# A change to a kernel

A Trainium2 kernel in raw Bass. Each change is traced through the code before it is run; then its result is given, and at the end why.

## The inputs

From the reference program:

~~~python
D_MODEL = 1024
BATCH = 1
SEQ = 512
DEPTH = 1
DEC_BATCH = 1
DEC_SEQ = 32
PAST_LEN = 256
CHUNK = 64
EPS = 1e-6
MLA_HEADS = 8
Q_LORA = 256
KV_LORA = 128
NOPE_DIM = 64
ROPE_DIM = 32
V_DIM = 64
ROPE_THETA = 10000.0
QBLK = 128
GLA_HEADS = 4
GLA_DK = 128
GLA_DV = 256
GATE_RANK = 16
GATE_TEMP = 16.0
GLA_BLOCK = 16
N_GROUPS = 4
EXPERTS_PER_GROUP = 8
N_EXPERTS = 32
TOP_K = 2
EXPERT_FF = 512
ROUTE_BLOCK = 128
IN_SPLITS = (Q_LORA, KV_LORA, ROPE_DIM, GLA_HEADS * GLA_DK, GLA_HEADS * GLA_DK, GLA_HEADS * GLA_DV, GATE_RANK, GLA_HEADS * GLA_DV, D_MODEL, D_MODEL)
IN_COLS = Q_LORA + KV_LORA + ROPE_DIM + 2 * GLA_HEADS * GLA_DK + 2 * GLA_HEADS * GLA_DV + GATE_RANK + 2 * D_MODEL
kernel_name = "streaming_mla_gla_hier_moe"
~~~

The reference program's inputs, by name, type and shape:

~~~text
x_prompt: float32 [1, 512, 1024]
x_sample: float32 [1, 32, 1024]
cache_ckv: float32 [1, 1, 256, 128]
cache_krope: float32 [1, 1, 256, 32]
state_gla: float32 [1, 1, 4, 128, 256]
w_in: float32 [1, 1024, 5552]
g_norm_mix: float32 [1, 1024]
g_qnorm: float32 [1, 256]
w_uq: float32 [1, 256, 768]
g_kvnorm: float32 [1, 128]
w_ukv: float32 [1, 128, 1024]
w_gate2: float32 [1, 16, 512]
b_gate2: float32 [1, 512]
g_gla_norm: float32 [1, 256]
w_branch_a: float32 [1, 512, 1024]
w_branch_b: float32 [1, 1024, 1024]
w_out: float32 [1, 1024, 1024]
g_norm_ffn: float32 [1, 1024]
w_router_group: float32 [1, 1024, 4]
b_router_group: float32 [1, 4]
w_router_expert: float32 [1, 1024, 32]
b_router_expert: float32 [1, 32]
w_exp_gate: float32 [1, 32, 1024, 512]
w_exp_up: float32 [1, 32, 1024, 512]
w_exp_down: float32 [1, 32, 512, 1024]
g_norm_final: float32 [1024]
~~~

## The kernel

This version passes the check below. Parts that the changes do not touch are left out, as marked.

~~~python
from contextlib import ExitStack
import numpy as np
import concourse.bass as bass
from concourse import mybir
ALU = mybir.AluOpType
ACT = mybir.ActivationFunctionType
AX = mybir.AxisListType
F32 = mybir.dt.float32
F32R = mybir.dt.float32r
BF16 = mybir.dt.bfloat16
U32 = mybir.dt.uint32
I32 = mybir.dt.int32
P = 128
D = 1024
SEQ, DEC, PAST = 512, 32, 256
TOK = SEQ + DEC
HALF = TOK // 2
NT = 5
# ... lines 19 to 21 left out
HEADS, Q_LORA, KV_LORA, NOPE, ROPE, VD = 8, 256, 128, 64, 32, 64
QK = NOPE + ROPE
ATT_SCALE = float(1.0 / np.sqrt(QK))
GH, DK, DV, RANK = 4, 128, 256, 16
# ... lines 26 to 30 left out
NBLK = NE + NOVER
PAIRS = NE // 2
NSETS = 3
# ... lines 34 to 44 left out
CONST_AT = {}
# ... lines 46 to 52 left out
def shape_constants():
    c = np.zeros((P, NCONST), np.float32)
    def put(name, a):
        at, n = CONST_AT[name]
# ... lines 57 to 72 left out
    put("base", np.arange(NE) * float(SLOTS))
    put("steps", np.arange(1, 9) * float(SLOTS))
# ... lines 75 to 80 left out
    put("blk_start", np.arange(1, NBLK) * float(SLOTS))
    put("tok_p", (r[:, None] + 1) * valid)
    put("tok_i", np.arange(NT) * float(P) * valid)
    put("half", (r[:, None] >= SLOTS) - 4.0)
    return c
EARLY_GR = 4
# ... lines 87 to 101 stand in the diff
WT = weight_tiles()
# ... lines 103 to 123 stand in the diff
LAST_OUT = {}
for _o, (_k, _j, _w) in enumerate(OUT):
    if _w is not None:
# ... lines 127 to 133 stand in the diff
    return DEC, SEQ, SEQ, PAST + DEC
def split_columns(n):
    return 4 * P if WT[n][0] == "wa" else D
class Steps:
    def __init__(self, eng, sem):
        self.eng, self.sem, self.n = eng, sem, 0
# ... lines 140 to 144 left out
def hT_high(nc, act, i, hTf_ready, hT_hi, hT_f, hT_hi_ready):
    act.wait_ge(hTf_ready, i + 1)
    nc.scalar.copy(hT_hi[:, :, i * P:i * P + ROWS[i]], hT_f[i][:, :, 0:ROWS[i]]).then_inc(hT_hi_ready, 1)
# ... lines 148 to 162 left out
def _build(nc, t, ctx):
    def sem(name):
        return ctx.enter_context(nc.semaphore(name))
    def flat(name):
        return t[name].rearrange("a b c -> (a b) c")
    BASE = 16512
    class Region:
        def __init__(self, at):
            self.at = at
        def __call__(self, name, shape, dt=F32, after=None):
            n = 1
            for s in shape[1:]:
                n *= s
            size = n * mybir.dt.size(dt)
            h = nc.alloc_sbuf_tensor_at(name, shape, dt, offset=self.at)
            self.at += (size + 31) // 32 * 32
            return h
    R = Region(BASE)
    X = R("x_rows", [P, NT, D])
    cst = R("cst", [P, NCONST])
    mean256 = R("mean256", [P, P])
    mean128 = R("mean128", [P, P])
    ones = R("ones", [P, P])
    eps_col = R("eps_col", [P, 1])
    qlow = R("qlow", [1, P], BF16)
    khigh = R("khigh", [1, P], BF16)
    g_mix = R("g_mix", [P, KD])
    g_q = R("g_q", [P, 2])
    g_kv = R("g_kv", [P, 1])
# ... lines 192 to 197 stand in the diff
    w_g2 = R("w_g2", [RANK + 1, GH * DK])
    st_x = R("st_x", [P, 6, NT])
    meta = R("meta", [1, NOVER + 1], I32)
    G1 = R("gather_at", [P, NBLK])
    S1 = R("scatter_at", [P, NBLK])
    gidx = R("gidx", [P, 1], U32)
    sidx = [R(f"sidx{n}", [P, 1], U32) for n in range(2)]
    gate = R("gate", [P, 2, NT])
    RING = R.at
    raw = [R(f"raw{n}", [P, D]) for n in range(NRAW)]
    whi = [R(f"whi{n}", [P, D], F32R) for n in range(NHIGH)]
    wlo = [R(f"wlo{n}", [P, D], F32R) for n in range(NSPLIT)]
    HT = R.at
    hT_hi = R("hT_hi", [P, KD, TOK], F32R)
    hT_lo = R("hT_lo", [P, KD, TOK], F32R)
    ARENA = R.at
    LAST = 229344
    A = Region(ARENA)
    oa_hi = A("oa_hi", [P, 4, TOK], F32R)
    oa_lo = A("oa_lo", [P, 4, TOK], F32R)
    glr = A("glr", [RANK + 1, TOK])
    AFTER_OA = A.at
    w_kv = A("w_kv", [P, D])
    ckvA = A("ckvA", [P, KEYS])
    kpeA = A("kpeA", [P, KEYS])
    VALUES = A.at
    V = A("V", [P, 7, HEADS * VD])
# ... lines 225 to 234 stand in the diff
    kr = A("kr", [P, TOK])
# ... lines 236 to 241 stand in the diff
    cqs = Q_("cqs", [P, 2, TOK])
    rq = Q_("rq", [P, TOK])
    S_ = Region(SM)
# ... lines 245 to 284 stand in the diff
    E_ = Region(YT)
# ... lines 286 to 292 stand in the diff
    K_ = Region(RING)
    xsb = K_("xsb", [P, D])
# ... lines 295 to 298 left out
    W_ = Region(K_.at)
    parts = [W_(f"we{n}", [P, 4096]) for n in range(3 * NSETS)]
    we = [parts[1:4], parts[4:7], [parts[0], parts[7], parts[8]]]
    PART = 16384
    assert K_.at + PART >= HT and K_.at + 6 * PART <= YT and K_.at + 7 * PART <= MG and W_.at >= F_.at
    RT = W_.at
    M_ = Region(RING + 4096)
# ... lines 306 to 313 left out
    vacant = M_("vacant", [P, NBLK])
    assert M_.at <= K_.at
# ... lines 316 to 321 stand in the diff
    proj = ctx.enter_context(nc.psum_tensor("proj", [P, 2, 2, 512], F32))
    bank = ctx.enter_context(nc.psum_tensor("bank", [P, 4, 512], F32))
    rows = nc.dram_tensor("token_rows", (TOK, D), F32, kind="Internal").ap()
    ys = nc.dram_tensor("expert_out", (4 * TOK, FF), F32, kind="Internal").ap()
# ... lines 326 to 334 left out
    proj_read = [sem(f"proj_read{n}") for n in range(2)]
# ... lines 336 to 354 left out
    proj_done = sem("proj_done")
# ... lines 356 to 360 left out
    q_ready = sem("q_ready")
    cache_T = sem("cache_T")
# ... lines 363 to 392 left out
    S_ready = sem("S_ready")
# ... lines 394 to 399 left out
    mg_ready = sem("mg_ready")
# ... lines 401 to 446 left out
    y_ready = sem("y_ready")
    y_last = sem("y_last")
# ... lines 449 to 454 stand in the diff
    consts_set = sem("consts_set")
    act_seq, dve_seq = sem("act_seq"), sem("dve_seq")
    def chunk_views(L, c):
# ... lines 458 to 460 left out
        def part(at, n):
            return ex[:, at:at + n]
        late = exq[c % 2]
        return (part(0, n0).rearrange("p (h s l) -> p h s l", h=GH, s=ns),
                part(n0, n1).rearrange("p (h s l) -> p h s l", h=GH, s=ns),
                part(n0 + n1, n1).rearrange("p (h l) -> p h l", h=GH),
                late[:, 0:n1].rearrange("p (h l) -> p h l", h=GH),
                late[:, GH * P:GH * P + GH].rearrange("p (h l) -> p h l", h=GH))
    T_ = Region(RT)
# ... lines 470 to 492 left out
    def _(sp):
        def weight_source(n):
            kind, j = WT[n]
            dst = raw[n % NRAW]
# ... lines 497 to 514 left out
        def load_weights(n):
            if n >= NRAW:
                sp.wait_ge(w_split, n - NRAW + 1)
            for dst, src in weight_source(n):
                sp.dma_start(dst, src).then_inc(w_loaded[n % NRAW], 16)
# ... lines 520 to 531 left out
        for part in range(2):
            sp.dma_start(w_kv[:, part * FF:(part + 1) * FF].rearrange("p (h c) -> p h c", c=NOPE),
                         w_ukv.rearrange("p (h t c) -> p t h c", t=2, c=NOPE)[:, part]).then_inc(kv_loaded, 16)
        sp.dma_start(caches[:, 0, :, :], t["cache_ckv"].rearrange("a b (c p) d -> p (a b c) d", p=P)).then_inc(caches_loaded, 16)
# ... lines 536 to 549 stand in the diff
                sp.dma_start(t["krope_prompt"].rearrange("a b (c p) d -> p (a b c) d", p=P), kbuf[:, 0:4, :]).then_inc(lat_stored, 16)
# ... lines 551 to 564 stand in the diff
            src = w[e:e + 1] if isinstance(e, int) else w[bass.ds(e, 1)]
            sp.dma_start(we[s][part][:, :], src.rearrange("o p n -> (o p) n")).then_inc(we_loaded[s][part], 16)
        sp.wait_ge(proj_done, OUT_INDEX["wb", 7] + 1)
# ... lines 568 to 573 stand in the diff
            sp.wait_ge(h2_ready, i + 1)
            sp.dma_start(rows[i * P:i * P + ROWS[i], :], h2[0:ROWS[i], i, :]).then_inc(rows_stored, 16)
# ... lines 576 to 596 left out
        with sp.If(n_more > 0):
            with sp.Fori(0, NOVER) as b:
                with sp.If(b < n_more):
                    e = sp.value_load(meta[0:1, bass.ds(b, 1)], min_val=0, max_val=NE - 1)
                    sp.wait_ge(more_free, b + 1)
                    for part in range(3):
                        w = (w_eg, w_eu, w_ed)[part]
                        sp.dma_start(we[0][part][:, :], w[bass.ds(e, 1)].rearrange("o p n -> (o p) n")).then_inc(more_w, 16)
# ... lines 605 to 609 left out
        for i in range(NT):
# ... lines 611 to 614 left out
            dst = flat("y_prompt")[i * P:(i + 1) * P, :] if i < 4 else flat("y_sample")
            sp.dma_start(dst, zo[i][0:ROWS[i], :]).then_inc(y_stored, 16)
        sp.wait_ge(y_stored, 16 * NT)
        sp.wait_ge(S_stored, 32)
        sp.wait_ge(lat_stored, 64)
    @block.gpsimd
    def _(pool):
        def split(n):
            c = split_columns(n)
            pool.wait_ge(w_high, n + 1)
            if n >= NSPLIT:
                pool.wait_ge(proj_done, LAST_OUT[n - NSPLIT] + 1)
# ... lines 627 to 632 left out
        def low_output(h):
            two = slice(2 * h, 2 * h + 2)
            pool.wait_ge(ob_high, h + 1)
            nc.gpsimd.tensor_tensor(ob_lo[:, two, :], gqk[:, two, :], ob_hi[:, two, :].bitcast(F32),
                                    ALU.subtract).then_inc(ob_ready, 1)
        def gate_output(h):
# ... lines 639 to 646 stand in the diff
                gate_output(h)
            for h in low_outputs_after.get(WT[n], ()):
# ... lines 649 to 662 left out
        for c in range(2):
            nc.gpsimd.tensor_tensor(q_i[:, c * NT:(c + 1) * NT, :], is_blk[:, c * NT:(c + 1) * NT, :],
                                    con("tok_i").unsqueeze(2).to_broadcast([P, NT, NBLK]), ALU.mult)
# ... lines 666 to 691 left out
                    pool.wait_ge(more_stored, b * 16 + 16)
                    pool.sem_inc(more_free, 1)
# ... lines 694 to 699 stand in the diff
            nc.gpsimd.tensor_tensor(zo[i][0:r, :], zo[i][0:r, :], g_fin[0:r, :], ALU.mult).then_inc(y_ready, 1)
    @block.tensor
    def _(pe):
        ident = con("ident")
        emitted = [0]
        def take(kind, j):
            o = emitted[0]
            assert OUT[o][:2] == (kind, j), (OUT[o], kind, j)
            emitted[0] += 1
            if o >= 2:
                pe.wait_ge(proj_read[o % 2], o // 2)
            return o, o % 2
        def add_x(slot, j):
            for i in range(NT):
                r = ROWS[i]
                for half in range(2):
                    a, b = max(i * P, half * HALF), min(i * P + r, (half + 1) * HALF)
                    if a < b:
# ... lines 718 to 731 stand in the diff
                    pe.wait_ge(ob_ready, k // 2 + 1)
                at = (k * 4 + j % 4) * P if kind == "uq" else k * P
                for half in range(2):
                    mm = pe.matmul(proj[:, slot, half, 0:HALF], w[:, at:at + P], r[:, k, half * HALF:(half + 1) * HALF],
# ... lines 736 to 742 stand in the diff
            pe.wait_ge(xn_ready, i + 1)
            if i >= 2:
                pe.wait_ge(hTf_ready, i - 1)
            for k in range(KD):
                at = (k % 4) * P
                mm = pe.transpose(bank[:, 2 * (i % 2) + k // 4, at:at + r], xn[i % 2][0:r, k * P:(k + 1) * P], ident[0:r, 0:r])
            mm.then_inc(xT_ready, 1)
        pe.wait_ge(hT_ready, NT)
        product("cq", 0)
        product("cq", 1)
        product("kv", 0)
        product("kr", 0)
        product("gr", 0)
        pe.wait_ge(consts_set, 1)
        pe.wait_ge(hTf_ready, NT)
        pe.wait_ge(proj_read[1], OUT_INDEX["cq", 1] // 2 + 1)
        pe.wait_ge(proj_read[0], OUT_INDEX["cq", 0] // 2 + 1)
# ... lines 760 to 764 left out
        pe.wait_ge(proj_read[0], OUT_INDEX["kv", 0] // 2 + 1)
# ... lines 766 to 774 left out
        mm.then_inc(cache_T, 1)
# ... lines 776 to 783 left out
        pe.transpose(bank[0:DEC, 2, 256:256 + ROPE], kpeA[64:96, SEQ + PAST:KEYS], ident[64:96, 64:96]).then_inc(out_T, 1)
# ... lines 785 to 790 left out
        for b in range(7):
            o, slot = take("V", b)
            r = P if b < 6 else DEC
            pe.matmul(proj[0:r, slot, 0, :], ckvA[:, b * P:b * P + r], w_kv[:, FF:2 * FF], start=True, stop=True)\
                .then_inc(proj_done, 1)
        def keys(hp):
            o, slot = take("K", hp)
            for half in range(2):
                mm = pe.matmul(proj[:, slot, half, 0:KEYS // 2], w_kv[:, hp * P:(hp + 1) * P],
                               ckvA[:, half * (KEYS // 2):(half + 1) * (KEYS // 2)], start=True, stop=True)
            mm.then_inc(proj_done, 1)
        def scores(u):
            hp, i, a = UNITS[u]
            h = 2 * hp + a
            r, q0, k0, n = unit_shape(i)
            if i == 0 and a == 0:
                ko = OUT_INDEX["K", hp]
                pe.wait_ge(proj_read[ko % 2], ko // 2 + 1)
                pe.wait_ge(q_ready, h + 2)
# ... lines 810 to 821 left out
        def turn_probs(u):
            hp, i, a = UNITS[u]
# ... lines 824 to 830 left out
        def pv(u):
            hp, i, a = UNITS[u]
            h = 2 * hp + a
# ... lines 834 to 839 left out
            for b, kr_, vb in blocks:
                mm = pe.matmul(bank[64 * a:64 * a + 64, 3, 0:r],
                               V[0:kr_, vb, h * VD:(h + 1) * VD], probT[u % 2][0:kr_, b * r:(b + 1) * r],
                               start=(b == 0), stop=(b == len(blocks) - 1))
            mm.then_inc(pv_done, 1)
        keys(0)
        keys(1)
        NU = len(UNITS)
# ... lines 848 to 864 stand in the diff
            if c == 4:
                pe.wait_ge(gate_abs, 1)
# ... lines 867 to 871 left out
        def decays(c):
# ... lines 873 to 877 left out
            for h in range(GH):
                mm = pe.matmul(bank[:, cum_bank(c), h * P:h * P + L], la[0:L, c, h * DK:(h + 1) * DK], con("tri16")[0:L, 0:L],
                               start=True, stop=True)
            mm.then_inc(cum_done, 1)
        def turn_values(j):
            o = OUT_INDEX["gv", j]
            pe.wait_ge(proj_read[o % 2], o // 2 + 1)
# ... lines 885 to 900 left out
        for c in range(NT):
# ... lines 902 to 918 left out
            if c >= 1:
                pe.wait_ge(attT_copied, c)
# ... lines 921 to 928 stand in the diff
            if c == 4:
                pe.wait_ge(state_loaded, 16)
                state = S_smp
            elif c:
                pe.wait_ge(S_ready, c)
                state = S_st
            for n in range(8):
                h = n // 2
                out = proj[:, slot, n // 4, (n % 4) * P:(n % 4) * P + L]
# ... lines 938 to 940 left out
            mm.then_inc(proj_done, 1)
            o, slot = take("st", c)
            pe.wait_ge(kdT_copied, c + 1)
            for h in range(GH):
                mm = pe.matmul(proj[:, slot, h // 2, (h % 2) * DV:(h % 2 + 1) * DV], kdT[0:L, h, :],
                               vtok[0:L, c, h * DV:(h + 1) * DV], start=True, stop=True)
            mm.then_inc(proj_done, 1)
        def o_mean(h):
            o, slot = take("om", h)
            pe.wait_ge(osq_ready, h + 1)
            for half in range(2):
                for j in range(2):
# ... lines 953 to 971 stand in the diff
            pe.wait_ge(x_loaded[i], 32)
        pe.wait_ge(w_rt_ready, 1)
# ... lines 974 to 980 left out
        for j in range(8):
            product("wo", j)
# ... lines 983 to 985 left out
        def x2_rows(i):
# ... lines 987 to 991 left out
            else:
                _, slot = take("x2", i)
# ... lines 994 to 1013 left out
        at = bank[:, 3, 0:NBLK]
# ... lines 1015 to 1020 left out
        pe.wait_ge(proj_read[0], len([o for o in range(len(OUT)) if o % 2 == 0]))
        pe.wait_ge(proj_read[1], len([o for o in range(len(OUT)) if o % 2 == 1]))
# ... lines 1023 to 1042 left out
        def pair(it, m):
# ... lines 1044 to 1048 left out
            for s in range(2):
                u = 2 * m + s
                w = we[u % NSETS]
                for part in range(2):
                    pe.wait_ge(we_loaded[u % NSETS][part], it * 32 + 16 * (u // NSETS) + 16)
# ... lines 1054 to 1082 left out
    def _(act):
        step = Steps(act, act_seq)
        need = [0] * NRAW
        def high(n):
# ... lines 1087 to 1089 left out
            nc.scalar.copy(whi[n % NHIGH][:, 0:c], raw[n % NRAW][:, 0:c]).then_inc(w_high, 1)
        def out_of(kind, j):
            o = OUT_INDEX[kind, j]
            act.wait_ge(proj_done, o + 1)
            w = OUT[o][2]
            if w is not None and LAST_OUT[w] == o and w + NHIGH < len(WT):
                high(w + NHIGH)
            return o, proj[:, o % 2, :, 0:HALF]
        def halves(ap):
            return ap.rearrange("p (a b) -> p a b", a=2)
        def root_mean_square(junk, src, out, done):
            step(nc.scalar.activation(junk, src, ACT.Square, accum_out=out))
            step.settle()
            nc.scalar.activation(out, out, ACT.Sqrt, scale=1.0 / D, bias=eps_col[0:out.shape[0], :]).then_inc(done, 1)
# ... lines 1104 to 1116 left out
        def output_gate(j):
            o, ps = out_of("gr", j)
            nc.scalar.activation(halves(grs[:, j, :]), ps, ACT.Silu).then_inc(proj_read[o % 2], 1)
        for j in range(2):
            o, ps = out_of("cq", j)
            nc.scalar.copy(halves(cq[:, j, :]), ps)
            nc.scalar.activation(halves(cqs[:, j, :]), ps, ACT.Square).then_inc(proj_read[o % 2], 1)
        o, ps = out_of("kv", 0)
        nc.scalar.copy(halves(kvr[:, :]), ps)
        nc.scalar.activation(halves(kvs[:, :]), ps, ACT.Square).then_inc(proj_read[o % 2], 1)
        o, ps = out_of("kr", 0)
        act.wait_ge(consts_set, 1)
        nc.scalar.copy(halves(kr[:, :]), ps)
        nc.scalar.copy(halves(glr[0:RANK, :]), ps[0:RANK]).then_inc(proj_read[o % 2], 1)
        act.wait_ge(xn_ready, NT)
        output_gate(0)
        for n, root in enumerate((rq, rk)):
            act.wait_ge(lat_mean, n + 1)
            nc.scalar.activation(halves(root[:, :]), bank[:, 2 * n:2 * n + 2, 0:HALF], ACT.Sqrt, bias=eps_col[:, :]).then_inc(lat_rms, 1)
        for j in range(1, EARLY_GR):
            output_gate(j)
        for h in range(HEADS):
            o, ps = out_of("uq", h)
            nc.scalar.mul(halves(qT[:, h, :]), ps, -ATT_SCALE).then_inc(proj_read[o % 2], 1)
        for b in range(7):
            o, _ = out_of("V", b)
            r = P if b < 6 else DEC
            nc.scalar.copy(V[0:r, b, :], proj[0:r, o % 2, 0, :]).then_inc(proj_read[o % 2], 1)
        def keys(hp):
            o, _ = out_of("K", hp)
            if hp >= 2:
                act.wait_ge(scores_ready, 10 * (hp - 1))
            if hp == 0:
                act.wait_ge(cqn_ready, 1)
            for a in range(2):
                last = nc.scalar.copy(kcat[hp % 2][0:NOPE, a, :].rearrange("p (c k) -> p c k", c=2),
                                      proj[64 * a:64 * a + 64, o % 2, :, 0:KEYS // 2])
            last.then_inc(proj_read[o % 2], 1)
        keys(0)
        keys(1)
        def exps(u):
            hp, i, a = UNITS[u]
# ... lines 1159 to 1164 left out
        def copy_turned(u):
            _, i, _ = UNITS[u]
# ... lines 1167 to 1169 left out
                act.wait_ge(pv_done, u - 1)
            if i < 4:
                nc.scalar.copy(probT[u % 2][:, 0:n], bank[:, 2, 0:n]).then_inc(probT_copied, 1)
# ... lines 1173 to 1195 stand in the diff
            nc.scalar.activation(la[0:L, c, :], bank[0:L, c % 4, :], ACT.Abs).then_inc(gate_abs, 1)
        act.wait_ge(gate_abs, NT)
        for func, scale, bias in ((ACT.Exp, -1.0, 0.0), (ACT.Ln, 1.0, 1.0)):
# ... lines 1199 to 1202 left out
        def copy_decays(c):
# ... lines 1204 to 1209 left out
            nc.scalar.copy(bS[:, :, 0:L], bank[:, cum_bank(c), :].rearrange("p (h l) -> p h l", h=GH)[:, :, 0:L]).then_inc(bS_ready, 1)
        def exponentials(c):
# ... lines 1212 to 1215 left out
            if c >= 2:
                act.wait_ge(S_ready, c - 1)
# ... lines 1218 to 1221 left out
        for j in range(8):
            o, ps = out_of("gv", j)
            if j >= 2:
                act.wait_ge(gvT_done, j - 1)
            nc.scalar.copy(halves(gvT[j % 2][:, :]), ps).then_inc(proj_read[o % 2], 1)
            if j == EARLY_CUM:
# ... lines 1228 to 1233 stand in the diff
                copy_decays(c + 1)
            act.wait_ge(kdT_done, c + 1)
            if c:
                act.wait_ge(proj_done, OUT_INDEX["st", c - 1] + 1)
            nc.scalar.copy(kdT[0:L, :, :], bank[0:L, 3, :].rearrange("p (h l) -> p h l", h=GH)).then_inc(kdT_copied, 1)
            act.wait_ge(attT_done, c + 1)
            nc.scalar.copy(attT[0:L, :, 0:L], bank[0:L, 2, :].rearrange("p (h l) -> p h l", h=GH)[:, :, 0:L])\
# ... lines 1241 to 1248 stand in the diff
        def o_squares(h):
            if h >= 2:
                act.wait_ge(proj_done, OUT_INDEX["om", h - 2] + 1)
            nc.scalar.activation(osq[h % 2][:, :, :], gqk[:, 2 * h:2 * h + 2, :], ACT.Square).then_inc(osq_ready, 1)
        def o_root(h):
            o, ps = out_of("om", h)
            if h >= 2:
                act.wait_ge(og_ready, h - 1)
            nc.scalar.activation(halves(ors[h % 2][:, :]), ps, ACT.Sqrt, bias=eps_col[:, :]).then_inc(proj_read[o % 2], 1)
# ... lines 1258 to 1289 stand in the diff
            out_of("wb", j)
        for j in range(8):
            o, ps = out_of("wo", j)
            nc.scalar.copy(halves(yT[:, j, :]), ps).then_inc(x2T_read, 1)
            act.wait_ge(x2T_read, j + 1)
            act.sem_inc(proj_read[o % 2], 1)
        act.wait_ge(logits_done, 1)
        nc.scalar.copy(halves(lgT[:, :]), bank[0:64, 2:4, 0:HALF]).then_inc(lgT_copied, 1)
# ... lines 1298 to 1304 left out
        nc.scalar.activation(st_x[:, 1, :], st_x[:, 1, :], ACT.Sqrt, scale=1.0 / D, bias=eps_col[:, :]).then_inc(x2_rms, 1)
        act.wait_ge(x2_inv, 1)
        for i in range(NT):
            r = ROWS[i]
            act.wait_ge(x2_ready, i + 1)
            nc.scalar.mul(h2[0:r, i, :], X[0:r, i, :], st_x[0:r, 4, i:i + 1]).then_inc(h2_ready, 1)
# ... lines 1311 to 1314 left out
        def pair(it, m):
            for s in range(2):
                act.wait_ge(up_done, it * (2 * NSETS) + 2 * m + s + 1)
                nc.scalar.activation(hg[0:SLOTS, s, :], proj[0:SLOTS, s, 0, :], ACT.Silu).then_inc(silu_done, 1)
# ... lines 1319 to 1322 left out
        with act.If(n_more > 0):
            with act.Fori(0, NOVER) as b:
                with act.If(b < n_more):
                    act.wait_ge(more_up, b + 1)
                    nc.scalar.activation(hg[0:SLOTS, 0, :], proj[0:SLOTS, 0, 0, :], ACT.Silu).then_inc(more_silu, 1)
        def last_scale(i):
            r = ROWS[i]
            act.wait_ge(comb_inv, i + 1)
            nc.scalar.mul(zo[i][0:r, :], X[0:r, i, :], st_x[0:r, 5, i:i + 1]).then_inc(y_scaled, 1)
# ... lines 1332 to 1338 left out
    def _(dve):
        step = Steps(dve, dve_seq)
        v = nc.vector
        def out_of(kind, j):
            o = OUT_INDEX[kind, j]
            dve.wait_ge(proj_done, o + 1)
            return o, proj[:, o % 2, :, 0:HALF]
        def halves(ap):
            return ap.rearrange("p (a b) -> p a b", a=2)
# ... lines 1348 to 1394 left out
        for dst, c0, n in ((0, 0, SEQ), (SEQ + PAST, SEQ, DEC)):
# ... lines 1396 to 1399 left out
        dve.wait_ge(proj_read[o % 2], o // 2 + 1)
# ... lines 1401 to 1412 left out
        dve.wait_ge(cache_T, 1)
# ... lines 1414 to 1419 left out
        v.tensor_copy(kbuf[0:DEC, 4, :], bank[0:DEC, 2, 256:256 + ROPE]).then_inc(out_copied, 1)
# ... lines 1421 to 1426 left out
        for h in range(HEADS):
            o = OUT_INDEX["uq", h]
            dve.wait_ge(proj_read[o % 2], o // 2 + 1)
            rotate(qT[:, h, :], ((qT[64:96, h, :], 0, TOK),), q_ready)
        def maximum(u):
            hp, i, a = UNITS[u]
# ... lines 1433 to 1435 left out
        def normalise(u):
            hp, i, a = UNITS[u]
# ... lines 1438 to 1443 left out
        def copy_out(w):
            hp, i, _ = UNITS[2 * w]
# ... lines 1446 to 1450 left out
            v.tensor_tensor(oa_lo[:, hp, q0:q0 + r], src, oa_hi[:, hp, q0:q0 + r].bitcast(F32), ALU.subtract).then_inc(oa_done, 1)
# ... lines 1452 to 1467 left out
        def exponents(c):
# ... lines 1469 to 1484 left out
            v.tensor_tensor(exKd, b[:, :, L - 1:L].to_broadcast([P, GH, L]), b, ALU.subtract).then_inc(ex_arg, 1)
# ... lines 1486 to 1506 left out
        def new_state(c):
            _, _, _, _, exD = chunk_views(ROWS[c], c)
            o, _ = out_of("st", c)
            new = proj[:, o % 2, :, :].rearrange("p a (n v) -> p (a n) v", v=DV)
            state = S_smp if c == 4 else S_st
            if c == 0:
                step(v.tensor_copy(state[:, :, :], new))
            else:
                if c == 4:
                    dve.wait_ge(state_loaded, 16)
                for h in range(GH):
                    step(v.scalar_tensor_tensor(state[:, h, :], state[:, h, :], exD[:, h, :], new[:, h, :], ALU.mult, ALU.add))
# ... lines 1519 to 1527 stand in the diff
            if c:
                dve.wait_ge(attT_done, c)
            v.tensor_tensor(att[0:L, :, 0:L], bank[0:L, 1, :].rearrange("p (h l) -> p h l", h=GH)[:, :, 0:L],
# ... lines 1531 to 1536 stand in the diff
            o = OUT_INDEX["om", h]
            r2 = ors[h % 2]
            dve.wait_ge(proj_read[o % 2], o // 2 + 1)
            inverse(r2[:, :], r2[:, :])
            dve.wait_ge(og_gated, h + 1)
            og = gqk[:, 2 * h:2 * h + 2, :]
# ... lines 1543 to 1567 stand in the diff
            v.tensor_tensor(mg_lo[:, j, :], mtmp[:, :], mg_hi[:, j, :].bitcast(F32), ALU.subtract).then_inc(mg_ready, 1)
            dve.wait_ge(mg_ready, j + 1)
        dve.wait_ge(proj_done, OUT_INDEX["wo", 7] + 1)
        step(v.memset(LG[:, :, :], 0.0))
        for i in range(NT):
# ... lines 1573 to 1575 left out
            if i not in (0, 3):
                dve.wait_ge(x2_ready, i + 1)
                dve.sem_inc(proj_read[OUT_INDEX["x2", i] % 2], 1)
# ... lines 1579 to 1583 left out
        for r, a, b in ((P, 0, 4), (DEC, 4, 5)):
            step(v.tensor_tensor(LG[0:r, a:b, :], raw_logits[0:r, a:b], st_x[0:r, 4, a:b].unsqueeze(2).to_broadcast([r, b - a, GROUPS + NE]),
# ... lines 1586 to 1732 left out
        def combine(i):
# ... lines 1734 to 1736 left out
            step(v.scalar_tensor_tensor(xi, zc[i][0:r, 0, :], gate[0:r, 0, i:i + 1], xi, ALU.mult, ALU.add))
            step.settle()
            v.scalar_tensor_tensor(xi, zc[i][0:r, 1, :], gate[0:r, 1, i:i + 1], xi, ALU.mult, ALU.add).then_inc(comb_done, 1)
        combine(0)
        for i in range(NT):
            if i + 1 < NT:
                combine(i + 1)
            dve.wait_ge(comb_rms, i + 1)
# ... lines 1745 to 1750 stand in the diff
       "w_branch_a", "w_branch_b", "w_out", "w_router_group", "b_router_group", "w_router_expert",
       "b_router_expert", "w_exp_gate", "w_exp_up", "w_exp_down", "g_norm_final"]
OUTS = [("y_prompt", (1, SEQ, D)), ("y_sample", (1, DEC, D)), ("ckv_prompt", (1, 1, SEQ, KV_LORA)),
        ("krope_prompt", (1, 1, SEQ, ROPE)), ("gla_prompt", (1, 1, GH, DK, DV)), ("ckv_sample", (1, 1, DEC, KV_LORA)),
        ("krope_sample", (1, 1, DEC, ROPE)), ("gla_sample", (1, 1, GH, DK, DV))]
def kernel(**inputs):
# ... lines 1757 to 1765 left out
    t = {n: nc.dram_tensor(f"in_{n}", a.shape, mybir.dt.from_np(a.dtype), kind="ExternalInput").ap() for n, a in arrays.items()}
    for n, shape in OUTS:
        t[n] = nc.dram_tensor(f"out_{n}", shape, F32, kind="ExternalOutput").ap()
# ... lines 1769 to 1771 left out
~~~

## The check

Each version is built for the chip and then run in the instruction-level simulator with its race detector on. The run must end, and the outputs must be finite and agree with the reference within bounds. A version can fail by a data race, a semaphore race, a deadlock, NaN or inf, wrong values, a read of memory that it has not written, or a refusal by the build. The simulator fills memory that was never written with NaN and refuses most reads of bytes that still belong to an earlier tile.

## Change 1, to the kernel above

~~~diff
--- before.py
+++ after.py
@@ -87,15 +87,23 @@
 EARLY_CUM = 4
 def cum_bank(c):
     return 0 if c else 2 + EARLY_CUM % 2
+ATT_FILL = [("gr", j) for j in range(EARLY_GR, 8)] + [("gq", j) for j in range(4)] + [("gk", j) for j in range(4)]
+PARTS = 3
+def fill_part(u):
+    p = u - 1
+    if 0 <= p < PARTS * len(ATT_FILL):
+        return (*ATT_FILL[p // PARTS], p % PARTS)
+    return None
+CHUNK_FILL = {0: [("ga", 0)], 1: [("wa", 0), ("ga", 1)], 2: [("wa", 1), ("ga", 2)], 3: [("wa", 2), ("ga", 3)]}
+EARLY_A = 6
 def weight_tiles():
     t = [("cq", 0), ("cq", 1), ("kv", 0), ("kr", 0)] + [("gr", j) for j in range(EARLY_GR)] + [("uq", 0), ("uq", 1)]
-    t += [("gq", j) for j in range(4)] + [("gk", j) for j in range(4)] + [("gv", j) for j in range(8)]
-    t += [("gr", j) for j in range(EARLY_GR, 8)]
-    for j in (0, 1):
+    t += ATT_FILL + [("gv", j) for j in range(8)]
+    for j in range(EARLY_A):
         t += [("ga", j), ("wa", j)]
-    for j in (0, 1):
+    for j in range(EARLY_A):
         t += [("gb", j), ("wb", j)]
-    for j in range(2, 8):
+    for j in range(EARLY_A, 8):
         t += [("ga", j), ("wa", j), ("gb", j), ("wb", j)]
     t += [("wo", j) for j in range(8)]
     return t
@@ -103,21 +111,28 @@
 WT_INDEX = {w: n for n, w in enumerate(WT)}
 NRAW, NHIGH, NSPLIT = 3, 3, 2
 NPAIR = HEADS // 2
+UNITS = [(hp, i, a) for hp in range(HEADS // 2) for i in range(NT) for a in range(2)]
+KEYS_AT = {10: 2, 22: 3}
 def outputs():
     o = []
     for n, (k, j) in enumerate(WT):
-        if (k == "gr" and j >= EARLY_GR) or (k, j) in (("ga", 0), ("wa", 0)):
+        if (k, j) in ATT_FILL or k in ("ga", "wa") and j < EARLY_A - 1:
             continue
         o += [(k, 4 * j + m, n) for m in range(4)] if k == "uq" else [(k, j, n)]
         if (k, j) == ("uq", 1):
-            o += [("V", b, None) for b in range(7)] + [("K", hp, None) for hp in range(NPAIR)]
+            o += [("V", b, None) for b in range(7)] + [("K", hp, None) for hp in range(2)]
+            for u in range(len(UNITS)):
+                if u in KEYS_AT:
+                    o.append(("K", KEYS_AT[u], None))
+                part = fill_part(u)
+                if part and part[2] == 0:
+                    o.append((*part[:2], WT_INDEX[part[:2]]))
         if (k, j) == ("gv", 7):
             for c in range(NT):
-                if c < 4:
-                    o.append(("gr", EARLY_GR + c, WT_INDEX["gr", EARLY_GR + c]))
+                o += [(*w, WT_INDEX[w]) for w in CHUNK_FILL.get(c, ())]
                 o += [("og", c, None), ("st", c, None)]
-            o += [("ga", 0, WT_INDEX["ga", 0]), ("om", 0, None), ("om", 1, None), ("wa", 0, WT_INDEX["wa", 0]),
-                  ("om", 2, None), ("om", 3, None)]
+            o += [("wa", 3, WT_INDEX["wa", 3]), ("ga", 4, WT_INDEX["ga", 4]), ("om", 0, None), ("om", 1, None),
+                  ("wa", 4, WT_INDEX["wa", 4]), ("om", 2, None), ("om", 3, None)]
     return o + [("x2", i, None) for i in (1, 2, 4)]
 OUT = outputs()
 OUT_INDEX = {(k, j): n for n, (k, j, _) in enumerate(OUT)}
@@ -127,7 +142,6 @@
         LAST_OUT[_w] = _o
 def n_loads(w):
     return {"kr": 4, "uq": 6}.get(w[0], 1)
-UNITS = [(hp, i, a) for hp in range(HEADS // 2) for i in range(NT) for a in range(2)]
 def unit_shape(i):
     if i < 4:
         return P, i * P, 0, P * (i + 1)
@@ -192,6 +206,7 @@
     g_gla = R("g_gla", [P, 2])
     g_ffn = R("g_ffn", [P, KD])
     g_rows = R("g_rows", [P, KD])
+    G_FIN = R.at
     g_fin = R("g_fin", [P, D])
     w_rt = R("w_rt", [P, KD, 64])
     b_rt = R("b_rt", [P, GROUPS + NE])
@@ -225,10 +240,6 @@
     qT = A("qT", [P, HEADS, TOK])
     KC = A.at
     kcat = [A(f"kcat{n}", [P, 2, KEYS]) for n in range(2)]
-    rtmp = A("rtmp", [P, 2, TOK])
-    caches = A("caches", [P, 2, 2, P])
-    obuf = A("obuf", [P, NT, KV_LORA])
-    kbuf = A("kbuf", [P, NT, ROPE])
     SM = A.at
     cqn_hi = A("cqn_hi", [P, 2, TOK], F32R)
     cqn_lo = A("cqn_lo", [P, 2, TOK], F32R)
@@ -236,6 +247,11 @@
     kvr = A("kvr", [P, TOK])
     kvs = A("kvs", [P, TOK])
     rk = A("rk", [P, TOK])
+    rtmp = A("rtmp", [P, 2, TOK])
+    caches = A("caches", [P, 2, 2, P])
+    obuf = A("obuf", [P, NT, KV_LORA])
+    kbuf = A("kbuf", [P, NT, ROPE])
+    GQK = LAST - 4096 - 8 * TOK * 4
     assert A.at <= LAST - 4096, A.at
     Q_ = Region(KC)
     cq = Q_("cq", [P, 2, TOK])
@@ -245,40 +261,45 @@
     prob = [S_(f"prob{n}", [P, SEQ]) for n in range(3)]
     probT = [S_(f"probT{n}", [P, SEQ]) for n in range(2)]
     stat = S_("stat", [P, 4, len(UNITS)])
+    assert S_.at <= GQK, (S_.at, GQK)
     A0 = Region(VALUES)
     xn = [A0(f"xn{n}", [P, D]) for n in range(2)]
     hT_f = [A0(f"hT_f{n}", [P, KD, P]) for n in range(NT)]
     squares = A0("squares", [P, D])
+    gqk = nc.alloc_sbuf_tensor_at("gqk", [P, 2 * GH, TOK], F32, offset=GQK)
     G = Region(AFTER_OA)
-    OG = G.at
-    gqk = G("gqk", [P, 2 * GH, TOK])
-    AFTER_OG = G.at
     gvT = [G(f"gvT{n}", [P, TOK]) for n in range(2)]
     vtok = G("vtok", [P, NT, GH * DV])
     la = G("la", [P, NT, GH * DK])
     GS = G.at
-    S_st = G("S_st", [P, GH, DV])
     bS = G("bS", [P, GH, P])
     ex = G("ex", [P, GH * 4 * P + 2 * GH * P])
     exq = [G(f"exq{n}", [P, GH * P + GH]) for n in range(2)]
     att = G("att", [P, GH, P])
     kdT = G("kdT", [P, GH, P])
     attT = G("attT", [P, GH, P])
-    assert G.at <= LAST - 4096, G.at
+    AFTER_G = G.at
+    sg0 = G("sg0", [P, TOK])
+    S_st = G("S_st", [P, GH, DV])
+    assert G.at <= GQK, (G.at, GQK)
     S_smp = nc.alloc_sbuf_tensor_at("S_smp", [P, GH, DV], F32, offset=LAST - 4096)
     grs = nc.alloc_sbuf_tensor_at("grs", [P, 8, TOK], F32, offset=BASE)
     G2 = Region(GS)
     lmin = G2("lmin", [P, NT, GH * DK])
-    N_ = Region(AFTER_OG)
-    ob_lo = nc.alloc_sbuf_tensor_at("ob_lo", [P, 8, TOK], F32R, offset=OG)
+    N_ = Region(AFTER_OA)
+    ob_lo = N_("ob_lo", [P, 8, TOK], F32R)
     ob_hi = N_("ob_hi", [P, 8, TOK], F32R)
-    sg = [N_(f"sg{n}", [P, TOK]) for n in range(2)]
+    sg1 = N_("sg1", [P, TOK])
     mtmp = N_("mtmp", [P, TOK])
-    msum = N_("msum", [P, TOK])
+    late_sums = [N_(f"msum{n}", [P, TOK]) for n in (3, 4, 5)]
+    MG0 = N_.at
+    sg2 = nc.alloc_sbuf_tensor_at("sg2", [P, TOK], F32, offset=N_.at)
     osq = [N_(f"osq{n}", [P, 2, TOK]) for n in range(2)]
-    MG0 = N_.at
-    assert N_.at <= GS
-    ors = [nc.alloc_sbuf_tensor_at(f"ors{n}", [P, TOK], F32, offset=at) for n, at in enumerate((BASE + 8 * TOK * 4, AFTER_OA - TOK * 4))]
+    ors = [N_(f"ors{n}", [P, TOK]) for n in range(2)]
+    assert N_.at <= AFTER_G, (N_.at, AFTER_G)
+    early_sums = [nc.alloc_sbuf_tensor_at(f"msum{n}", [P, TOK], F32, offset=at)
+                  for n, at in enumerate((BASE + 8 * TOK * 4, G_FIN, AFTER_OA - TOK * 4))]
+    msum = early_sums + late_sums + late_sums[0:2]
     MG = (LAST - 2 * 8 * TOK * 4) // 32 * 32
     YT = MG - 8 * TOK * 4
     assert MG >= MG0
@@ -286,7 +307,6 @@
     yT = E_("yT", [P, 8, TOK])
     mg_hi = E_("mg_hi", [P, 8, TOK], F32R)
     mg_lo = E_("mg_lo", [P, 8, TOK], F32R)
-    msum1 = nc.alloc_sbuf_tensor_at("msum1", [P, TOK], F32, offset=E_.at - TOK * 4)
     F_ = Region(MG)
     h2 = F_("h2", [P, NT, D])
     lgT = F_("lgT", [64, TOK])
@@ -316,6 +336,8 @@
     Z_ = Region(K_.at + PART)
     zc = [Z_(f"zc{n}", [P, 2, D]) for n in range(NT)]
     zo = [Z_(f"zo{n}", [P, D]) for n in range(NT)]
+    def gate_home(n, j):
+        return sg1 if n else sg0 if j < EARLY_A else sg2
     def con(name, rows=P):
         at, n = CONST_AT[name]
         return cst[0:rows, at:at + n]
@@ -449,6 +471,7 @@
     lat_stored = sem("lat_stored")
     const_loaded = sem("const_loaded")
     sides_loaded = sem("sides_loaded")
+    g_fin_loaded = sem("g_fin_loaded")
     kv_loaded = sem("kv_loaded")
     caches_loaded = sem("caches_loaded")
     state_loaded = sem("state_loaded")
@@ -536,14 +559,13 @@
         sp.dma_start(caches[:, 1, :, 64:96], t["cache_krope"].rearrange("a b (c p) d -> p (a b c) d", p=P)).then_inc(caches_loaded, 16)
         sp.dma_start(w_g2[0:RANK, :], flat("w_gate2")).then_inc(sides_loaded, 16)
         sp.dma_start(w_g2[RANK:RANK + 1, :], t["b_gate2"]).then_inc(sides_loaded, 16)
-        sp.dma_start(g_fin[:, :], t["g_norm_final"].rearrange("(a d) -> a d", a=1).to_broadcast([P, D])).then_inc(sides_loaded, 16)
         sp.dma_start(b_rt[:, 0:GROUPS], t["b_router_group"].to_broadcast([P, GROUPS])).then_inc(sides_loaded, 16)
         sp.dma_start(b_rt[:, GROUPS:], t["b_router_expert"].to_broadcast([P, NE])).then_inc(sides_loaded, 16)
         sp.dma_start(w_rt[:, :, 0:GROUPS], flat("w_router_group").rearrange("(k p) c -> p k c", p=P)).then_inc(sides_loaded, 16)
         sp.dma_start(w_rt[:, :, GROUPS:GROUPS + NE], flat("w_router_expert").rearrange("(k p) c -> p k c", p=P)).then_inc(sides_loaded, 16)
         for n in range(NRAW, len(WT)):
             load_weights(n)
-            if n == WT_INDEX["gq", 2]:
+            if n == WT_INDEX["gr", EARLY_GR]:
                 sp.wait_ge(out_copied, 1)
                 sp.dma_start(t["ckv_prompt"].rearrange("a b (c p) d -> p (a b c) d", p=P), obuf[:, 0:4, :]).then_inc(lat_stored, 16)
                 sp.dma_start(t["ckv_sample"].rearrange("a b p d -> (a b p) d"), obuf[0:DEC, 4, :]).then_inc(lat_stored, 16)
@@ -551,14 +573,15 @@
                 sp.dma_start(t["krope_sample"].rearrange("a b p d -> (a b p) d"), kbuf[0:DEC, 4, :]).then_inc(lat_stored, 16)
             if n == WT_INDEX["gv", 5]:
                 sp.dma_start(S_smp[:, :, :], t["state_gla"].rearrange("a b h p v -> p (a b h) v")).then_inc(state_loaded, 16)
-            if n == WT_INDEX["ga", 1]:
+            if n == WT_INDEX["ga", 5]:
                 sp.wait_ge(S_ready, 4)
                 sp.dma_start(t["gla_prompt"].rearrange("a b h p v -> p (a b h) v"), S_st[:, :, :]).then_inc(S_stored, 16)
                 sp.wait_ge(S_ready, 5)
                 sp.dma_start(t["gla_sample"].rearrange("a b h p v -> p (a b h) v"), S_smp[:, :, :]).then_inc(S_stored, 16)
-            if 0 <= n - WT_INDEX["ga", 3] < NT:
-                i = n - WT_INDEX["ga", 3]
+            if 0 <= n - WT_INDEX["ga", 6] < NT:
+                i = n - WT_INDEX["ga", 6]
                 sp.wait_ge(ob_ready, GH)
+                sp.wait_ge(mg_ready, 1)
                 sp.dma_start(X[0:ROWS[i], i, :], x_src(i)).then_inc(x_loaded[i], 16)
         def load_expert(s, part, e):
             w = (w_eg, w_eu, w_ed)[part]
@@ -568,6 +591,7 @@
         sp.wait_ge(mg_ready, 8)
         for s, part in ((0, 0), (0, 1), (0, 2), (1, 0), (1, 1)):
             load_expert(s, part, s)
+        sp.dma_start(g_fin[:, :], t["g_norm_final"].rearrange("(a d) -> a d", a=1).to_broadcast([P, D])).then_inc(g_fin_loaded, 16)
         sp.wait_ge(proj_done, OUT_INDEX["wo", 7] + 1)
         load_expert(2, 0, 2)
         for i in range(NT):
@@ -639,8 +663,8 @@
             two = slice(2 * h, 2 * h + 2)
             pool.wait_ge(osq_ready, h + 1)
             nc.gpsimd.tensor_tensor(gqk[:, two, :], gqk[:, two, :], grs[:, two, :], ALU.mult).then_inc(og_gated, 1)
-        gates_after = {("wa", 0): (0, 1), ("ga", 1): (2, 3)}
-        low_outputs_after = {("ga", 1): (0,), ("wa", 1): (1,), ("gb", 0): (2,), ("wb", 0): (3,)}
+        gates_after = {("wa", 4): (0, 1), ("ga", 5): (2, 3)}
+        low_outputs_after = {("ga", 5): (0,), ("wa", 5): (1,), ("gb", 0): (2,), ("wb", 0): (3,)}
         for n in range(len(WT)):
             split(n)
             for h in gates_after.get(WT[n], ()):
@@ -694,6 +718,7 @@
         for s in range(2):
             pool.wait_ge(ys_stored[s], 16 * PAIRS)
         pool.sem_inc(all_stored, 1)
+        pool.wait_ge(g_fin_loaded, 16)
         for i in range(NT - 1):
             r = ROWS[i]
             pool.wait_ge(y_scaled, i + 1)
@@ -718,14 +743,18 @@
                         pe.matmul(proj[:, slot, half, a - half * HALF:b - half * HALF], X[0:r, i, j * P:(j + 1) * P],
                                   ident[0:r, a - i * P:b - i * P], start=False, stop=False)
         def product(kind, j):
-            o, slot = take(kind, j)
+            taken = take(kind, j)
+            product_part(kind, j, taken, 0, 1)
+        def product_part(kind, j, taken, part, parts):
+            o, slot = taken
             n = OUT[o][2]
             hi, lo = whi[n % NHIGH], wlo[n % NSPLIT]
             nk, rhi, rlo = {"uq": (2, cqn_hi, cqn_lo), "wa": (4, oa_hi, oa_lo), "wb": (8, ob_hi, ob_lo),
                             "wo": (8, mg_hi, mg_lo)}.get(kind, (KD, hT_hi, hT_lo))
             terms = [(k, w, r) for k in range(nk) for w, r in ((hi, rhi), (hi, rlo), (lo, rhi))]
             pe.wait_ge(w_split, n + 1)
-            for m, (k, w, r) in enumerate(terms):
+            size = len(terms) // parts
+            for m, (k, w, r) in list(enumerate(terms))[part * size:(part + 1) * size]:
                 if (kind, j) == ("wo", 0) and m % 3 == 0:
                     pe.wait_ge(mg_ready, k + 1)
                 if (kind, j) == ("wb", 0) and m % 6 == 0:
@@ -736,7 +765,8 @@
                                    start=(m == 0), stop=(m == len(terms) - 1))
                 if kind == "wo" and m == 0:
                     add_x(slot, j)
-            mm.then_inc(proj_done, 1)
+            if part == parts - 1:
+                mm.then_inc(proj_done, 1)
         pe.wait_ge(const_loaded, 112)
         for i in range(NT):
             r = ROWS[i]
@@ -848,17 +878,19 @@
         for u in range(NU + 3):
             if u < NU:
                 scores(u)
-                if u % 10 == 0 and u // 10 in (1, 2):
-                    keys(u // 10 + 1)
+                if u in KEYS_AT:
+                    keys(KEYS_AT[u])
+            fill = fill_part(u)
+            if fill:
+                kind, j, part = fill
+                if part == 0:
+                    filling = take(kind, j)
+                product_part(kind, j, filling, part, PARTS)
             if 2 <= u < NU + 2:
                 turn_probs(u - 2)
             if u >= 3:
                 pv(u - 3)
-        for j in range(4):
-            product("gq", j)
-        for j in range(4):
-            product("gk", j)
-        pe.wait_ge(sides_loaded, 112)
+        pe.wait_ge(sides_loaded, 96)
         pe.wait_ge(oa_done, 20)
         for c in range(NT):
             L = ROWS[c]
@@ -921,8 +953,8 @@
             for h in range(GH):
                 mm = pe.transpose(bank[0:L, 2, h * P:h * P + L], att[0:L, h, 0:L], ident[0:L, 0:L])
             mm.then_inc(attT_done, 1)
-            if c < 4:
-                product("gr", EARLY_GR + c)
+            for kind, j in CHUNK_FILL.get(c, ()):
+                product(kind, j)
             o, slot = take("og", c)
             pe.wait_ge(attT_copied, c + 1)
             state = None
@@ -953,19 +985,19 @@
                     mm = pe.matmul(proj[:, slot, half, 0:HALF], mean256[:, :], osq[h % 2][:, j, half * HALF:(half + 1) * HALF],
                                    start=(j == 0), stop=(j == 1))
             mm.then_inc(proj_done, 1)
-        product("ga", 0)
+        product("wa", 3)
+        product("ga", 4)
         o_mean(0)
         o_mean(1)
-        product("wa", 0)
+        product("wa", 4)
         o_mean(2)
         o_mean(3)
-        product("ga", 1)
-        product("wa", 1)
-        product("gb", 0)
-        product("wb", 0)
-        product("gb", 1)
-        product("wb", 1)
-        for j in range(2, 8):
+        product("ga", 5)
+        product("wa", 5)
+        for j in range(EARLY_A):
+            product("gb", j)
+            product("wb", j)
+        for j in range(EARLY_A, 8):
             for kind in ("ga", "wa", "gb", "wb"):
                 product(kind, j)
         for i in range(NT):
@@ -1173,23 +1205,35 @@
             else:
                 nc.scalar.copy(probT[u % 2][:, 0:2 * DEC], bank[:, 2, 0:2 * DEC])
                 nc.scalar.copy(probT[u % 2][0:DEC, 2 * DEC:3 * DEC], bank[0:DEC, 2, 2 * DEC:3 * DEC]).then_inc(probT_copied, 1)
+        def evict(kind, j):
+            o, ps = out_of(kind, j)
+            if kind == "gr":
+                nc.scalar.copy(halves(grs[:, j, :]), ps).then_inc(proj_read[o % 2], 1)
+            if kind == "gq":
+                if j == 0:
+                    act.wait_ge(lat_stored, 64)
+                    act.wait_ge(q_ready, HEADS)
+                    act.wait_ge(cache_T, 1)
+                nc.scalar.mul(halves(gqk[:, j, :]), ps, float(DK) ** -0.5).then_inc(proj_read[o % 2], 1)
+            if kind == "gk":
+                nc.scalar.copy(halves(gqk[:, 4 + j, :]), ps).then_inc(proj_read[o % 2], 1)
         NU = len(UNITS)
         for u in range(NU + 2):
             if u < NU:
                 exps(u)
-                if u % 10 == 0 and u // 10 in (1, 2):
-                    keys(u // 10 + 1)
+                if u in KEYS_AT:
+                    keys(KEYS_AT[u])
             if u >= 2:
                 copy_turned(u - 2)
+            fill = fill_part(u)
+            if fill and fill[2] == PARTS - 1:
+                evict(*fill[:2])
         act.wait_ge(pv_done, NU)
         act.wait_ge(oa_done, NU // 2)
-        act.wait_ge(lat_stored, 64)
-        for j in range(4):
-            o, ps = out_of("gq", j)
-            nc.scalar.mul(halves(gqk[:, j, :]), ps, float(DK) ** -0.5).then_inc(proj_read[o % 2], 1)
-        for j in range(4):
-            o, ps = out_of("gk", j)
-            nc.scalar.copy(halves(gqk[:, 4 + j, :]), ps).then_inc(proj_read[o % 2], 1)
+        late = grs[:, EARLY_GR:8, :]
+        o = OUT_INDEX["gr", 7]
+        act.wait_ge(proj_read[o % 2], o // 2 + 1)
+        step(nc.scalar.activation(late, late, ACT.Silu))
         for c in range(NT):
             L = ROWS[c]
             act.wait_ge(gate_min, c + 1)
@@ -1228,6 +1272,12 @@
                 copy_decays(0)
             if j == EARLY_CUM + 1:
                 exponentials(0)
+        def gate_value(n, kind, j):
+            o, ps = out_of(kind, j)
+            if j >= 1:
+                u = OUT_INDEX[("wa", "wb")[n], j - 1]
+                act.wait_ge(proj_read[u % 2], u // 2 + 1)
+            nc.scalar.activation(halves(gate_home(n, j)[:, :]), ps, ACT.Sigmoid).then_inc(proj_read[o % 2], 1)
         for c in range(NT):
             L = ROWS[c]
             if c + 1 < NT:
@@ -1241,8 +1291,11 @@
                 .then_inc(attT_copied, 1)
             if c + 1 < NT:
                 exponentials(c + 1)
-            if c < 4:
-                output_gate(EARLY_GR + c)
+            for kind, j in CHUNK_FILL.get(c, ()):
+                if kind == "ga":
+                    gate_value(0, "ga", j)
+                else:
+                    out_of("wa", j)
             o, _ = out_of("og", c)
             src = proj[:, o % 2, :, :].rearrange("p a (n l) -> p (a n) l", n=4)[:, :, 0:L]
             nc.scalar.copy(gqk[:, :, c * P:c * P + L], src).then_inc(proj_read[o % 2], 1)
@@ -1258,32 +1311,28 @@
         def o_high(h):
             act.wait_ge(og_ready, h + 1)
             nc.scalar.copy(ob_hi[:, 2 * h:2 * h + 2, :], gqk[:, 2 * h:2 * h + 2, :]).then_inc(ob_high, 1)
-        def gate_value(n, kind, j):
-            o, ps = out_of(kind, j)
-            if j >= 1:
-                u = OUT_INDEX[("wa", "wb")[n], j - 1]
-                act.wait_ge(proj_read[u % 2], u // 2 + 1)
-            nc.scalar.activation(halves(sg[n][:, :]), ps, ACT.Sigmoid).then_inc(proj_read[o % 2], 1)
         ogo = OUT_INDEX["og", 4]
         act.wait_ge(proj_read[ogo % 2], ogo // 2 + 1)
+        out_of("wa", 3)
+        act.wait_ge(S_ready, NT)
         o_squares(0)
         o_squares(1)
-        gate_value(0, "ga", 0)
+        gate_value(0, "ga", 4)
         o_root(0)
         o_squares(2)
         o_root(1)
         o_squares(3)
-        out_of("wa", 0)
+        out_of("wa", 4)
         o_high(0)
         o_root(2)
         o_high(1)
         o_root(3)
-        gate_value(0, "ga", 1)
+        gate_value(0, "ga", 5)
         o_high(2)
-        out_of("wa", 1)
+        out_of("wa", 5)
         o_high(3)
         for j in range(8):
-            if j >= 2:
+            if j >= EARLY_A:
                 gate_value(0, "ga", j)
                 out_of("wa", j)
             gate_value(1, "gb", j)
@@ -1519,9 +1568,16 @@
             step.settle()
             v.nop().then_inc(S_ready, 1)
             dve.sem_inc(proj_read[o % 2], 1)
-        dve.wait_ge(sides_loaded, 112)
+        dve.wait_ge(sides_loaded, 96)
         v.tensor_tensor(w_rt[:, :, :], w_rt[:, :, :], g_ffn[:, :].unsqueeze(2).to_broadcast([P, KD, 64]), ALU.mult)\
             .then_inc(w_rt_ready, 1)
+        def branch(n, j):
+            g = OUT_INDEX[("ga", "gb")[n], j]
+            dve.wait_ge(proj_read[g % 2], g // 2 + 1)
+            o, ps = out_of(("wa", "wb")[n], j)
+            dst = mtmp if n else msum[j]
+            v.tensor_tensor(halves(dst[:, :]), ps, halves(gate_home(n, j)[:, :]), ALU.mult).then_inc(proj_read[o % 2], 1)
+            dve.wait_ge(proj_read[o % 2], o // 2 + 1)
         for c in range(NT):
             L = ROWS[c]
             dve.wait_ge(att_done, c + 1)
@@ -1531,6 +1587,9 @@
                             con("causal")[0:L, 0:L].unsqueeze(1).to_broadcast([L, GH, L]), ALU.mult).then_inc(att_masked, 1)
             if c + 1 < NT:
                 exponents(c + 1)
+                for kind, j in CHUNK_FILL.get(c, ()):
+                    if kind == "wa":
+                        branch(0, j)
                 decayed(c + 1)
             new_state(c)
         def normed_output(h):
@@ -1543,25 +1602,19 @@
             for n in range(2):
                 last = v.scalar_tensor_tensor(og[:, n, :], og[:, n, :], g_gla[:, n:n + 1], r2[:, :], ALU.mult, ALU.mult)
             last.then_inc(og_ready, 1)
-        def branch(n, j):
-            g = OUT_INDEX[("ga", "gb")[n], j]
-            dve.wait_ge(proj_read[g % 2], g // 2 + 1)
-            o, ps = out_of(("wa", "wb")[n], j)
-            dst = mtmp if n else msum1 if j == 1 else msum
-            v.tensor_tensor(halves(dst[:, :]), ps, halves(sg[n][:, :]), ALU.mult).then_inc(proj_read[o % 2], 1)
-            dve.wait_ge(proj_read[o % 2], o // 2 + 1)
+        branch(0, 3)
         normed_output(0)
-        branch(0, 0)
+        branch(0, 4)
         normed_output(1)
         normed_output(2)
         normed_output(3)
         dve.wait_ge(S_stored, 32)
-        branch(0, 1)
+        branch(0, 5)
         for j in range(8):
-            if j >= 2:
+            if j >= EARLY_A:
                 branch(0, j)
             branch(1, j)
-            step(v.tensor_tensor(mtmp[:, :], mtmp[:, :], (msum1 if j == 1 else msum)[:, :], ALU.add))
+            step(v.tensor_tensor(mtmp[:, :], mtmp[:, :], msum[j][:, :], ALU.add))
             step.settle()
             step(v.tensor_copy(mg_hi[:, j, :], mtmp[:, :]))
             step.settle()
@@ -1745,6 +1798,7 @@
             v.reciprocal(st_x[0:ROWS[i], 5, i:i + 1], st_x[0:ROWS[i], 2, i:i + 1]).then_inc(comb_inv, 1)
         i, r = NT - 1, ROWS[NT - 1]
         dve.wait_ge(comb_inv, NT)
+        dve.wait_ge(g_fin_loaded, 16)
         v.scalar_tensor_tensor(zo[i][0:r, :], X[0:r, i, :], st_x[0:r, 5, i:i + 1], g_fin[0:r, :], ALU.mult, ALU.mult)\
             .then_inc(y_last, 1)
 INS = ["x_prompt", "x_sample", "cache_ckv", "cache_krope", "state_gla", "w_in", "w_uq", "w_ukv", "w_gate2", "b_gate2",
~~~

### Trace

1. Inventory, in diff order.
- Order tables: ATT_FILL (gr4-7, gq0-3, gk0-3 in three parts each), CHUNK_FILL, EARLY_A=6, K2/K3 at units 10/22, new OUT.
- SBUF: rtmp, caches, obuf and kbuf behind rk; gqk at GQK; S_st behind sg0; sg0/sg1/sg2; six msum places (eight uses); osq, ors; msum0 in X's tail, msum1 in g_fin, msum2 in glr; msum1's old home gone.
- SP: g_fin load moved late with `g_fin_loaded`; sides_loaded 112 to 96; latent stores at gr4; state stores at ga5; X reload at ga6 with a `mg_ready` wait.
- Pool: gates and low outputs shifted; g_fin wait.
- PE: `product_part`, fills in attention and chunks, new tail order.
- ACT: `evict`, late Silu, gate values in chunks, S_ready wait.
- DVE: `branch` in chunks, `msum[j]`, g_fin wait.

2. Does OUT agree with PE's `take` order? `fill_part(u)` uses p=u-1, valid for u=1..36; NU=40. u=1: gr4 part 0; u=3: gr4 part 2; u=10: p=9, K2 then gr7 part 0; u=22: p=21, K3 then gq3 part 0; u=36: gk3 part 2. outputs() places K before the part at the same u, as PE does. The chunks give ga0,og0,st0 | wa0,ga1,og1,st1 | wa1,ga2,og2,st2 | wa2,ga3,og3,st3 | og4,st4, then wa3,ga4,om0,om1,wa4,om2,om3,ga5,wa5. PE emits the same. The skip covers ga/wa below 5, so ga5 and wa5 come from the ordinary line. The assertion in `take` holds.

3. Is accumulation sound across parts? 24 terms split 8/8/8, start only at m=0, stop at m=23, increment only in part 2. Between parts PE writes the four `bank` banks, not this proj slot; K falls at part 0 and takes the other slot. The Trainium skill's PSUM page says the clear covers only the matmul's own bank, so the partial sum survives.

4. Can attention deadlock on slots? Sequence K0,K1,gr4,gr5,gr6,K2,gr7,gq0. At u=10 K2 needs gr5 read (ACT u=6) and gr7 needs gr6 read (ACT u=9). ACT at u=9 needs scores(9) and turn_probs(7), both issued by PE at u=9. At u=22 gq3 needs gq2 read at u=21, again earlier. kcat reuse: keys(2) waits scores_ready 10, keys(3) waits 20, both issued. Closed.

5. Weight ring: ACT calls `out_of` for every weighted output in WT order, including wa0-2 in chunks, so `high(w+3)` remains ordered. split(gr4), n=10, needs high from gr3. SP's `out_copied` wait at gr4 depends on transposes ahead of V and on weights already loaded. No cycle.

6. gqk is now live during attention. GQK = 229344-4096-17408 = 207840, end 225248. From AFTER_OA, SM is 55040, the cqn to rk block ends at 72448, and kbuf at 82048; some of these bytes can lie under gqk. Who still uses them when gq0 is evicted at u=15? ACT waits lat_stored 64 (four DMAs from obuf/kbuf), q_ready HEADS, cache_T 1 (PE reads of caches). Is HEADS one short, given `q_ready, h + 2`? That wait stands only under a==0, where h is even and both h and h+1 are needed, so h+2 means one increment per head, total 8. All rotations through rtmp are covered. kvr, kvs and rk are consumed before.

7. Layout sums relative to AFTER_OA. gvT 0, vtok 4352, la 24832, GS 35072, bS to 37120, ex to 49408, exq to 53568, att 55616, kdT 57664, attT 59712, sg0 61888, S_st 65984. ob_lo 0, ob_hi 17408, sg1 34816, mtmp 36992, sums 39168/41344/43520, MG0 45696, osq to 54400, ors to 58752 <= 59712. S_.at is 65920. The bound is AFTER_OA <= 141856; the absolute total needs NCONST, whose lines are left out, so the sum cannot be formed. The printed sizes alone come to about 135500 plus cst, leaving room for some 1580 constant columns.

8. Does early writing of msum3 or osq destroy chunk data? `branch(0,3)` waits wa3's proj_done, after PE's og4 and st4, and follows new_state(4) on DVE. osq0 and osq1 (45696-54400) touch exq0, whose exD new_state(4) reads; `act.wait_ge(S_ready, NT)` stands before o_squares(0). ors1 touches attT, read by no later PE work. sg2 covers the first half of osq0, but ga6 comes after om3. sg0 can reach into mg_hi's range; its last read is branch(0,5), before any mg_hi write, and j=6,7 use sg2. msum[6] and msum[7] reuse msum3 and msum4 after their sums settled.

9. Early sums. msum0 is BASE+17408..19584 inside X's 20480, beyond grs; the X reload waits ob_ready 4 and mg_ready 1, which follows msum0's read. msum1 uses 2176 of g_fin's 4096 bytes; the DMA follows mg_ready 8, and both readers wait g_fin_loaded 16. msum2 lies on glr, whose gate matmuls precede gv. sides_loaded has six DMAs left: 96.

10. Chunk 1: ACT runs exponentials(2), then waits wa0 and ga1, then DVE's wa0 read. DVE issues exponents(2) before branch(0,0), and decayed(2) after it, so ACT's exponentials are not held by branch. og1 needs wa0 read by DVE; st1 needs ga1 read by ACT. Chunk 3 has c+1<NT, so branch(0,2) runs. sg0 reuse waits the preceding wa read. Closed.

11. Tail: after split(wa4) Pool waits osq_ready 2, which ACT posts before ga4. om3 needs wa4 read, which needs normed_output(0), which needs og_gated 1. split(ga5) needs high from `out_of("wa",3)`, already run. o_high(0) precedes ga5. low_output(3) comes after split(wb0), needing only wa5. SP at ga5 waits S_ready 4 and 5, whose chunks use weights up to ga3. DVE's S_stored wait keeps S_st and S_smp intact before mg_hi/mg_lo. mg_lo also covers gqk, but wb0's proj_done implies ob_ready 4.

12. Late Silu: grs 4-7 hold raw copies. The gr7 proj_read wait covers gr4 and gr6 on its slot; gr5 is covered since K2's take required its read. Pool reads grs after osq_ready, posted later by ACT; the Trainium skill calls ScalarE strict FIFO. For banks 0-3, removing gq/gk after attention leaves `oa_done, 20` before the gate matmuls.

13. Weighing: no fault is established. The riskiest access is the eviction into gqk, some of whose bytes can lie over rtmp/obuf, closed by `act.wait_ge(q_ready, HEADS)` with lat_stored 64. What remains is the space assertion whose total cannot be formed, and unseen waits. The forecast is a pass.

Verdict before the run: it passes the check (chance of passing: 80 in 100).

### Result

The version passed the check. It also gave the right result on a Trainium2 chip.

## Why change 1 passed

A near version read memory that it had not written, or went out of bounds:

~~~text
RuntimeError: Attempt to read data for sbuf tensor mg_hi_154 (id: 111) accessed memory that's potentially conflicting with
  - sg0_134 (line 191, 
~~~

From that version to this one:

~~~diff
--- before.py
+++ after.py
@@ -290,8 +290,9 @@
     ob_lo = N_("ob_lo", [P, 8, TOK], F32R)
     ob_hi = N_("ob_hi", [P, 8, TOK], F32R)
-    sg = [sg0, N_("sg1", [P, TOK])]
+    sg1 = N_("sg1", [P, TOK])
     mtmp = N_("mtmp", [P, TOK])
     late_sums = [N_(f"msum{n}", [P, TOK]) for n in (3, 4, 5)]
     MG0 = N_.at
+    sg2 = nc.alloc_sbuf_tensor_at("sg2", [P, TOK], F32, offset=N_.at)
     osq = [N_(f"osq{n}", [P, 2, TOK]) for n in range(2)]
     ors = [N_(f"ors{n}", [P, TOK]) for n in range(2)]
@@ -336,4 +337,6 @@
     zc = [Z_(f"zc{n}", [P, 2, D]) for n in range(NT)]
     zo = [Z_(f"zo{n}", [P, D]) for n in range(NT)]
+    def gate_home(n, j):
+        return sg1 if n else sg0 if j < EARLY_A else sg2
     def con(name, rows=P):
         at, n = CONST_AT[name]
@@ -1275,5 +1278,5 @@
                 u = OUT_INDEX[("wa", "wb")[n], j - 1]
                 act.wait_ge(proj_read[u % 2], u // 2 + 1)
-            nc.scalar.activation(halves(sg[n][:, :]), ps, ACT.Sigmoid).then_inc(proj_read[o % 2], 1)
+            nc.scalar.activation(halves(gate_home(n, j)[:, :]), ps, ACT.Sigmoid).then_inc(proj_read[o % 2], 1)
         for c in range(NT):
             L = ROWS[c]
@@ -1574,5 +1577,5 @@
             o, ps = out_of(("wa", "wb")[n], j)
             dst = mtmp if n else msum[j]
-            v.tensor_tensor(halves(dst[:, :]), ps, halves(sg[n][:, :]), ALU.mult).then_inc(proj_read[o % 2], 1)
+            v.tensor_tensor(halves(dst[:, :]), ps, halves(gate_home(n, j)[:, :]), ALU.mult).then_inc(proj_read[o % 2], 1)
             dve.wait_ge(proj_read[o % 2], o // 2 + 1)
         for c in range(NT):
~~~

The tightest place is the gate buffer of branch a. `MG` is 194528, so `mg_hi` fills 194528 to 211936. `sg0` starts 59712 bytes after `AFTER_OA`. The printed sizes put `AFTER_OA` near 135500 plus `cst`, and the assertion `G.at <= GQK` caps it at 141856. So `sg0` lies inside `mg_hi`, likely over some of blocks 0 to 4.

For j below 6 this is harmless: ScalarE writes the gates and `branch(0, 5)` makes the last read before DVE writes any `mg_hi`. Gates 6 and 7 come after blocks of `mg_hi` have been written, while PE reads those blocks only in the `wo` products.

The line that holds is `return sg1 if n else sg0 if j < EARLY_A else sg2`. `sg2` starts 45696 bytes after `AFTER_OA` and ends at 189728 at most, below `MG`. It shares bytes with `osq0`, whose last reader precedes `ga6`.

The near version used `sg[n]`, so gates 6 and 7 went to `sg0`. Its message names a read of `mg_hi` conflicting with `sg0`; the reader is not named, likely a `wo` matmul. The deciding rule, that a read must not meet bytes since taken by another tensor, comes from the message; the overlap comes from the code.

The trace in hindsight. The forecast was right. Step 8 decided it: "its last read is branch(0,5), before any mg_hi write, and j=6,7 use sg2" is exactly the property the near version lacked. The recounts agree: `GQK` 207840, `S_.at` 65920 and `MG0` 45696 past `AFTER_OA`, bound 141856, six side loads giving 96.

Step 7 could not form the space total because `NCONST` is left out; the build settles that. Step 6 gave no line for "kvr, kvs and rk are consumed before", and step 9 relied on partly omitted code for the reads of `glr`; the pass leaves both without a simulator fault. Step 13 ranked the eviction into `gqk` as riskiest, whereas the near version broke at the `sg0` and `mg_hi` overlap that step 8 had closed.

To carry over. When a scratch buffer with a fixed address is used in both an early and a late phase, compute its bytes against every buffer that becomes live between its uses, and check its last write as well as its first.
